# A change to a kernel

A Trainium2 kernel in raw Bass. Each change is traced through the code before it is run; then its result is given, and at the end why.

## The inputs

From the reference program:

~~~python
D_MODEL = 2048
BATCH = 1
SEQ = 512
DEPTH = 1
DEC_BATCH = 1
DEC_SEQ = 64
PAST_LEN = 128
CHUNK = 64
N_BRANCH = 3
BRANCH_W = 1024
POOL_WINDOWS = (2, 4, 8, 16)
N_POOL_GROUPS = 4
POOL_GROUP_W = BRANCH_W // N_POOL_GROUPS
POOL_STATE = 15
SB_HEADS = 8
SB_HEAD_DIM = BRANCH_W // SB_HEADS
SB_Q_BLOCK = 128
ML_HEADS = 4
ML_HEAD_DIM = BRANCH_W // ML_HEADS
F_BIAS_INIT = 3.0
RMS_EPS = 1e-6
NEG_BIG = -1e30
OFF_POOL = 0
OFF_SB_Q = OFF_POOL + BRANCH_W
OFF_SB_K = OFF_SB_Q + BRANCH_W
OFF_SB_V = OFF_SB_K + BRANCH_W
OFF_ML_Q = OFF_SB_V + BRANCH_W
OFF_ML_K = OFF_ML_Q + BRANCH_W
OFF_ML_V = OFF_ML_K + BRANCH_W
OFF_ML_O = OFF_ML_V + BRANCH_W
OFF_ML_I = OFF_ML_O + BRANCH_W
OFF_ML_F = OFF_ML_I + ML_HEADS
OFF_Z = OFF_ML_F + ML_HEADS
OFF_GATE = OFF_Z + N_BRANCH * BRANCH_W
IN_COLS = OFF_GATE + N_BRANCH * D_MODEL
kernel_name = "hybrid_pool_stickbreak_mlstm_stream_step"
_drawn_inputs = setup_inputs
def setup_inputs(seed: int = 0) -> dict:
    key = jax.random.key(seed)
    ks = jax.random.split(key, 20)
    nrm = jax.random.normal
    f32 = jnp.float32
    x_prompt = nrm(ks[0], (BATCH, SEQ, D_MODEL), f32)
    x_sample = nrm(ks[1], (DEC_BATCH, DEC_SEQ, D_MODEL), f32)
    cache_sb_k = nrm(ks[2], (DEPTH, DEC_BATCH, PAST_LEN, SB_HEADS, SB_HEAD_DIM), f32)
    cache_sb_v = nrm(ks[3], (DEPTH, DEC_BATCH, PAST_LEN, SB_HEADS, SB_HEAD_DIM), f32)
    state_pool = nrm(ks[4], (DEPTH, DEC_BATCH, POOL_STATE, BRANCH_W), f32)
    state_ml_c = 0.1 * nrm(ks[5], (DEPTH, DEC_BATCH, ML_HEADS, ML_HEAD_DIM, ML_HEAD_DIM), f32)
    state_ml_n = 0.1 * nrm(ks[6], (DEPTH, DEC_BATCH, ML_HEADS, ML_HEAD_DIM), f32)
    state_ml_m = 0.5 * nrm(ks[7], (DEPTH, DEC_BATCH, ML_HEADS), f32)
    g_pre = 1.0 + 0.05 * nrm(ks[8], (DEPTH, D_MODEL), f32)
    w_in = nrm(ks[9], (DEPTH, D_MODEL, IN_COLS), f32) * (D_MODEL ** -0.5)
    b_if = jnp.stack([0.1 * nrm(ks[10], (DEPTH, ML_HEADS), f32),
                      F_BIAS_INIT + 0.1 * nrm(ks[11], (DEPTH, ML_HEADS), f32)], axis=1)
    w_pool = nrm(ks[12], (DEPTH, N_POOL_GROUPS, POOL_GROUP_W, POOL_GROUP_W), f32) * (POOL_GROUP_W ** -0.5)
    pool_scale = 1.0 + 0.1 * nrm(ks[13], (DEPTH, BRANCH_W), f32)
    ml_hnorm = 1.0 + 0.05 * nrm(ks[14], (DEPTH, BRANCH_W), f32)
    w_branch = nrm(ks[15], (DEPTH, N_BRANCH, BRANCH_W, D_MODEL), f32) * (BRANCH_W ** -0.5)
    w_out = nrm(ks[16], (DEPTH, D_MODEL, D_MODEL), f32) * (D_MODEL ** -0.5)
    g_post = 1.0 + 0.05 * nrm(ks[17], (DEPTH, D_MODEL), f32)
    return {"x_prompt": x_prompt, "x_sample": x_sample,
            "cache_sb_k": cache_sb_k, "cache_sb_v": cache_sb_v, "state_pool": state_pool,
            "state_ml_c": state_ml_c, "state_ml_n": state_ml_n, "state_ml_m": state_ml_m,
            "g_pre": g_pre, "w_in": w_in, "b_if": b_if, "w_pool": w_pool, "pool_scale": pool_scale,
            "ml_hnorm": ml_hnorm, "w_branch": w_branch, "w_out": w_out, "g_post": g_post}
def setup_inputs(seed=0):
    import zlib
    import numpy as np
    out = dict(_drawn_inputs(seed))
    spreads = {}
    factors = {'cache_sb_k': 2.772, 'state_ml_n': 48.375, 'state_ml_m': 3.163, 'ml_hnorm': 3.575}
    for name, (base, spread) in spreads.items():
        noise = np.random.default_rng([zlib.crc32(name.encode()), seed]).standard_normal(out[name].shape)
        drawn = base * np.exp(spread * noise) if base else spread * noise
        out[name] = jnp.asarray(drawn.astype(out[name].dtype))
    for name, factor in factors.items():
        out[name] = (out[name] * factor).astype(out[name].dtype)
    return out
~~~

## The kernel

This version passes the check below. Parts that the changes do not touch are left out, as marked.

~~~python
import concourse.bass as bass
from concourse import mybir
from contextlib import ExitStack
F32 = mybir.dt.float32
F32R = mybir.dt.float32r
ALU = mybir.AluOpType
ACT = mybir.ActivationFunctionType
AXX = mybir.AxisListType.X
P = 128
D = 2048
KD = D // P
W = 1024
KW = W // P
TP, TS = 512, 64
T = TP + TS
# ... lines 16 to 18 left out
MLH, MDH = 4, 256
MC = MDH // P
# ... lines 21 to 24 left out
NBR = 3
# ... lines 26 to 29 left out
NT = TP // P
NB = NT + 1
# ... lines 32 to 36 left out
ML_IT, ML_HALVES, ML_TILES = MLH, 20, 10
# ... lines 38 to 46 left out
SB_W = 1408
# ... lines 48 to 69 left out
class Steps:
    def __init__(self, eng, sem):
        self.eng, self.sem, self.base, self.i, self.per, self.k = eng, sem, 0, 0, 0, 0
# ... lines 73 to 77 left out
    def link(self, ins):
        self.k += 1
        ins.then_inc(self.sem, 1)
        self.eng.wait_ge(self.sem, self.i * self.per + (self.base + self.k))
def hybrid_layer(nc, x_prompt, x_sample, cache_sb_k, cache_sb_v, state_pool, state_ml_c, state_ml_n,
# ... lines 83 to 94 left out
    xp_v = x_prompt.rearrange("a (m p) d -> p (a m) d", p=P)
# ... lines 96 to 104 left out
    gated_dram = nc.dram_tensor("gated_scratch", (2 * NBR * KW * P, T), F32R, kind="Internal").ap()
    rows_dram = nc.dram_tensor("rows_scratch", (2, MLH * T), F32, kind="Internal").ap()
    gated_v = gated_dram.rearrange("(s k p) t -> p s k t", s=2, p=P)
    ctx = ExitStack()
    with ctx:
        def sb(name, shape, dt=F32, where=ctx):
            return where.enter_context(nc.sbuf_tensor(name, shape, dt))
        def sem(name):
            return ctx.enter_context(nc.semaphore(name))
        x_hi = sb("x_hi", [P, KD, T], F32R)
        x_lo = sb("x_lo", [P, KD, T], F32R)
        raw = sb("raw", [P, RAW, HK, P])
        w_hi = sb("w_hi", [P, RING, HK, P], F32R)
# ... lines 118 to 125 stand in the diff
        with ExitStack() as e:
# ... lines 127 to 146 stand in the diff
                pooled = sb("pooled", [P, 2, T], where=e2)
                first = sb("first", [P, PST + 1], where=e2)
                inv_cnt = sb("inv_cnt", [P, PST + 1], where=e2)
                wp = sb("wp", [P, 1, 2, 2 * P], where=e2)
                spool = sb("spool", [PST, W], where=e2)
                pool_row = sb("pool_row", [PST, 4 * P], where=e2)
                state_row = sb("state_row", [P, KW, PST + 1], where=e2)
                if_rows = sb("if_rows", [2 * MLH, T], where=e2)
                softp = sb("softp", [2 * MLH, T], where=e2)
                lf = sb("lf", [2 * MLH, T], where=e2)
                fsel = sb("fsel", [MLH, T], where=e2)
                fcum = sb("fcum", [MLH, T], where=e2)
                arow = sb("arow", [MLH, T], where=e2)
                grow = sb("grow", [MLH, T], where=e2)
                frow = sb("frow", [MLH, T], where=e2)
            mask = sb("mask", [P, MASK_W], where=e)
            XA = sb("XA", [P, SB_W], where=e)
            qT = sb("qT", [P, MC, T], where=e)
            kT = sb("kT", [P, MC, T], where=e)
            vT = sb("vT", [P, MC, T], where=e)
# ... lines 167 to 172 stand in the diff
                past_v = sb("past_v", [P, P], where=e2)
            with ExitStack() as e2:
                mk_tok = sb("mk_tok", [P, NB, MDH], where=e2)
                mv_tok = sb("mv_tok", [P, NB, MDH + 1], where=e2)
                c0 = sb("c0", [P, MC, MDH], where=e2)
                og = sb("og", [P, MC, T], where=e2)
                num = sb("num", [P, MC, T], where=e2)
                den = sb("den", [P, T], where=e2)
                qw = sb("qw", [P, MC, TS], where=e2)
                n0b = sb("n0b", [P, MC, P], where=e2)
                n_out = sb("n_out", [P, 2, MLH * MC], where=e2)
# ... lines 184 to 189 stand in the diff
        with ExitStack() as e:
            x_again = sb("x_again", [P, NB, D], where=e)
            y_tok = sb("y_tok", [P, NB, D], where=e)
            yT = sb("yT", [P, T], where=e)
            ysq = sb("ysq", [P, NB, P], where=e)
            ysums = sb("ysums", [P, NB, KD], where=e)
            gpost_b = sb("gpost_b", [P, D], where=e)
        ROWS = 2 * MLH
        ss_x, rs_x = small[:, 0:NB], small[:, NB:2 * NB]
        ss_y, rs_y = small[:, 10:10 + NB], small[:, 15:15 + NB]
        bif, m0row = small[0:ROWS, 20:21], small[0:MLH, 21:22]
        pp = ctx.enter_context(nc.psum_tensor("pp", [P, 4, 512], F32))
        M = ctx.enter_context(nc.psum_tensor("M", [P, 4 * 512], F32))
# ... lines 203 to 206 left out
        def evacuated(eng, t):
            eng.wait_ge(psum_free[t.base % 2], t.count(2))
        w_loaded = [sem(f"w_loaded{r}") for r in range(RAW)]
        w_hi_ready, w_lo_ready, w_used = sem("w_hi_ready"), sem("w_lo_ready"), sem("w_used")
# ... lines 211 to 217 stand in the diff
        sig_ready, dabs_ready = sem("sig_ready"), sem("dabs_ready")
        g_ready, ghi_ready, glo_ready, g_stored = sem("g_ready"), sem("ghi_ready"), sem("glo_ready"), sem("g_stored")
        spool_loaded, sptr_done, sptr_copied = sem("spool_loaded"), sem("sptr_done"), sem("sptr_copied")
        wp_loaded, pooled_ready, wpool_done = sem("wp_loaded"), sem("pooled_ready"), sem("wpool_done")
        urow_copied, urow_stored = sem("urow_copied"), sem("urow_stored")
        past_k_loaded, past_v_loaded = sem("past_k_loaded"), sem("past_v_loaded")
# ... lines 224 to 229 stand in the diff
        gate_loads, m_stored, rows_stored = sem("gate_loads"), sem("m_stored"), sem("rows_stored")
        c0_loaded, mktr_done, mktok_ready, kw_ready = sem("c0_loaded"), sem("mktr_done"), sem("mktok_ready"), sem("kw_ready")
        D_ready, W_ready, Wm_ready = sem("D_ready"), sem("W_ready"), sem("Wm_ready")
        scores_done, sw_ready, mvtr_done, mvtok_ready = sem("scores_done"), sem("sw_ready"), sem("mvtr_done"), sem("mvtok_ready")
        num_done, num_ready, squares_ready = sem("num_done"), sem("num_ready"), sem("squares_ready")
# ... lines 235 to 241 stand in the diff
        @block.sync
        def _(sp):
            def load(n, src):
                if n.base >= RAW:
# ... lines 246 to 248 left out
            def load_tile(n, col):
                load(n, w_in_v[:, 0:HK, bass.ds(col, P)])
                load(n + 1, w_in_v[:, HK:2 * HK, bass.ds(col, P)])
            for m in range(NT):
                sp.dma_start(xt[:, m, :], xp_v[:, m, :]).then_inc(x_loaded[m], 16)
                if m == 0:
                    sp.dma_start(gpre_b[:, :], g_pre[0, :].partition_broadcast(P)).then_inc(gain_loaded, 16)
            sp.dma_start(xt[0:TS, NT, :], x_sample[0, :, :]).then_inc(x_loaded[NT], 16)
            load_tile(At(0), OFF_MI)
            with sp.Fori(0, POOL_IT) as g:
# ... lines 259 to 283 left out
            for m in range(NB):
# ... lines 285 to 287 left out
                else:
                    sp.dma_start(y_sample[0, :, :], y_tok[0:TS, m, :]).then_inc(y_stored, 16)
            sp.wait_ge(y_stored, 16 * NB)
        @block.tensor
        def _(pe):
# ... lines 293 to 312 left out
            pe.sem_inc(wpool_done, 1)
            pe.wait_ge(consts_ready, 4)
# ... lines 315 to 323 left out
            pe.wait_ge(xlo_done, 4 * NB)
# ... lines 325 to 357 left out
            def head(i, is_first):
# ... lines 359 to 370 left out
                if is_first:
# ... lines 372 to 374 left out
                transposes([(M[:, j * P:(j + 1) * P], kT[:, 0, TOKEN0[j]:TOKEN0[j] + P]) for j in range(NB)]
                           + [(M[:, NB * P:(NB + 1) * P], past_k[:, :])]).then_inc(ktr_done, 1)
# ... lines 377 to 380 left out
                pe.wait_ge(g_ready, i + 8)
                for kb, col, w, q0 in SB_BLOCKS:
                    keys = k_tok[:, NB * P:(NB + 1) * P] if kb == "past" else kT[:, 0, TOKEN0[kb]:TOKEN0[kb] + P]
                    m = nc.tensor.matmul(M[:, col:col + w], keys, qT[:, 0, q0:q0 + w], start=True, stop=True)
# ... lines 385 to 400 stand in the diff
            head(0, True)
            with pe.Fori(1, SB_IT) as i:
                head(i, False)
            tile(At(H_ML), At(T_ML))
            weigh_values(SB_IT - 1)
            def ml_head(i, is_first):
                n, t = At(H_ML, i, ML_HALVES), At(T_ML, i, ML_TILES)
                for c in range(1 if is_first else 0, 5):
# ... lines 409 to 413 left out
                transposes([(M[:, MDH * j + P * c:MDH * j + P * (c + 1)], kT[:, c, TOKEN0[j]:TOKEN0[j] + P])
                            for j in range(NB) for c in range(MC)]).then_inc(mktr_done, 1)
                tile(n + 10, t + 5)
                pe.wait_ge(mktok_ready, i + 1)
                for kb, col, w, q0 in ML_BLOCKS:
# ... lines 419 to 426 left out
                transposes([(M[:, MDH * j + P * c:MDH * j + P * (c + 1)], vT[:, c, TOKEN0[j]:TOKEN0[j] + P])
                            for j in range(NB) for c in range(MC)]).then_inc(mvtr_done, 1)
# ... lines 429 to 453 left out
                pe.wait_ge(ssq_read, i + 1)
# ... lines 455 to 464 left out
            with pe.Fori(0, NBR) as b:
                with pe.Fori(0, 4) as dd:
                    it = b * 4 + dd
                    n, t = At(H_MG, it, MG_HALVES), At(T_MG, it, MG_TILES)
                    for j in (0, 2):
                        for c in range(2):
                            tile(n + (3 * j + 2 * c), t + (2 * j + c))
                        if j == 0:
                            pe.wait_ge(gt_loaded, b * 32 + 32)
                        for c in range(2):
                            half(n + (3 * j + 4 + c), t + (2 * j + 2 + c), gt_hi, gt_lo, 0, True, True)
            def to_tokens(t, nr, is_first):
# ... lines 477 to 479 left out
                at = 1024 * (nr.base % 2)
                transposes([(M[:, at + P * m:at + P * (m + 1)], yT[:, m * P:(m + 1) * P]) for m in range(NT)]
                           + [(M[0:TS, at + 512:at + 640], yT[:, TP:T])]).then_inc(ytr_done, 1)
            def out_tiles(d, is_first):
# ... lines 484 to 486 left out
                for j in range(2):
                    for s in range(2):
                        if is_first and j == 0:
                            pe.wait_ge(mlo_ready, HK * (s + 1))
# ... lines 491 to 493 left out
            pe.wait_ge(state_ready, MLH + 1)
# ... lines 495 to 499 left out
        def _(act):
# ... lines 501 to 513 left out
            def gated_hi(k):
                act.wait_ge(g_ready, k)
                if not (isinstance(k, int) and k == 1):
                    act.wait_ge(g_stored, (k - 1) * 32)
                nc.scalar.activation(g_hi[:, :], gated[:, :], ACT.Copy).then_inc(ghi_ready, 1)
# ... lines 519 to 528 left out
            def x_parts(m):
                rows = P if m < NT else TS
                for q in range(4):
                    act.wait_ge(xtr_done, 4 * m + q + 1)
                    nc.scalar.activation(x_hi[:, 4 * q:4 * q + 4, m * P:m * P + rows],
                                         M[:, 512 * q:512 * (q + 1)].rearrange("p (j r) -> p j r", j=4)[:, :, 0:rows],
                                         ACT.Copy).then_inc(xhi_done, 1)
            act.wait_ge(small_cleared, 1)
# ... lines 537 to 574 left out
            def head(i, is_first):
# ... lines 576 to 578 left out
                if not is_first:
                    gated_hi(i + 8)
                split2(n + 4)
                if is_first:
                    act.wait_ge(gate_dve, 4)
                    nc.scalar.activation(EM[:, :, :], EM[:, :, :], ACT.Exp, scale=-1.0).then_inc(gate_act, 1)
                    nc.scalar.activation(wend[:, :, :], wend[:, :, :], ACT.Exp).then_inc(gate_act, 1)
                    nc.scalar.activation(decay[:, :], decay[:, :], ACT.Exp).then_inc(gate_act, 1)
                    nc.scalar.activation(wi[:, :, :], wi[:, :, :], ACT.Exp, scale=-1.0).then_inc(gate_act, 1)
                split2(n + 6)
                act.wait_ge(zs_ready, i + 1)
                steps.link(nc.scalar.activation(XB[:, :], XA[:, :], ACT.Abs))
# ... lines 591 to 596 stand in the diff
                nc.scalar.activation(XB[:, :], XA[:, :], ACT.Exp).then_inc(a_ready, 1)
            head(0, True)
            with act.Fori(1, SB_IT) as i:
                head(i, False)
# ... lines 601 to 603 left out
            with act.Fori(0, ML_IT) as i:
# ... lines 605 to 622 left out
                act.wait_ge(dmax_ready, i + 1)
# ... lines 624 to 627 left out
                act.wait_ge(ssq_read, i + 1)
# ... lines 629 to 632 left out
            def merge_tiles(it, is_first, is_last):
                n, t = At(H_MG, it, MG_HALVES), At(T_MG, it, MG_TILES)
                for j in (0, 2):
# ... lines 636 to 643 left out
                    if is_last and j == 2:
                        act.wait_ge(branch_done, (NBR - 1) * KD - 2)
                        merged_hi(0, KD - 2)
            def merged_hi(k0, k1):
                for k in range(k0, k1):
                    nc.scalar.activation(x_hi[:, k, :], merged[:, k, :], ACT.Copy).then_inc(mhi_ready, 1)
            act.wait_ge(state_ready, MLH + 1)
            act.wait_ge(g_stored, 32 * NBR * KW)
# ... lines 652 to 655 left out
            act.wait_ge(branch_done, (NBR - 1) * KD)
            merged_hi(KD - 2, KD)
            def squares(nr, is_first):
# ... lines 659 to 661 left out
                for m in range(NB):
                    rows = P if m < NT else TS
                    at = 1024 * (nr.base % 2) + P * m
# ... lines 665 to 681 left out
        def _(dve):
            steps = Steps(dve, dve_steps)
            def split_lo(n):
                dve.wait_ge(w_hi_ready, n.value(1))
                nc.vector.tensor_tensor(w_lo[:, n.base % RING, :, :], raw[:, n.base % RAW, :, :],
                                        w_hi[:, n.base % RING, :, :].bitcast(F32), ALU.subtract).then_inc(w_lo_ready, 1)
# ... lines 688 to 690 left out
            def read_tile(out, n_last, t, scale=None):
                dve.wait_ge(w_used, n_last.value(1))
                if scale is None:
# ... lines 694 to 700 left out
            def gated_lo(k):
                dve.wait_ge(ghi_ready, k)
                nc.vector.tensor_tensor(g_lo[:, :], gated[:, :], g_hi[:, :].bitcast(F32), ALU.subtract
                                        ).then_inc(glo_ready, 1)
# ... lines 705 to 710 stand in the diff
                                        ).then_inc(ms_ready, 1)
            def normalise(m):
                rows = P if m < NT else TS
                dve.wait_ge(root_x_ready, m + 1)
                steps.link(nc.vector.reciprocal(rs_x[:, m:m + 1], rs_x[:, m:m + 1]))
                if m == 0:
                    dve.wait_ge(gain_loaded, 16)
                nc.vector.scalar_tensor_tensor(xt[0:rows, m, :], xt[0:rows, m, :], rs_x[0:rows, m:m + 1],
                                               gpre_b[0:rows, :], ALU.mult, ALU.mult).then_inc(xs_ready, 1)
            def x_parts(m):
                rows = P if m < NT else TS
                for q in range(4):
                    dve.wait_ge(xhi_done, 4 * m + q + 1)
                    nc.vector.tensor_tensor(x_lo[:, 4 * q:4 * q + 4, m * P:m * P + rows],
                                            M[:, 512 * q:512 * (q + 1)].rearrange("p (j r) -> p j r", j=4)[:, :, 0:rows],
                                            x_hi[:, 4 * q:4 * q + 4, m * P:m * P + rows].bitcast(F32),
                                            ALU.subtract).then_inc(xlo_done, 1)
# ... lines 728 to 747 left out
            dve.wait_ge(vectors_loaded, 16 * VECTORS)
# ... lines 749 to 758 left out
            nc.vector.tensor_copy(state_row[:, :, 1:PST + 1],
                                  M[:, 0:16 * KW].rearrange("p (k s) -> p k s", k=KW)[:, :, 0:PST]).then_inc(sptr_copied, 1)
# ... lines 761 to 779 left out
            for g in range(POOL_IT):
                n, t = At(H_POOL + g * POOL_HALVES), At(T_POOL + g * POOL_TILES)
                w = WINDOWS[g]
                for c in range(2):
# ... lines 784 to 790 left out
                    nc.vector.tensor_copy(u[:, b:b + TS], src[:, 1, TP - TH:TH]).then_inc(psum_free[(t + c).base % 2], 1)
                    evacuated(dve, t + c)
                    steps.begin(0, w.bit_length())
                    at, src, lo = 0, u, 0
                    for s in range(w.bit_length() - 1):
                        lo += 1 << s
                        dst = sums[:, at, :]
                        steps.link(nc.vector.tensor_tensor(dst[:, lo:UW], src[:, lo:UW], src[:, lo - (1 << s):UW - (1 << s)], ALU.add))
                        src, at = dst, 1 - at
# ... lines 800 to 804 left out
                    nc.vector.scalar_tensor_tensor(pooled[:, c, TP:T], src[:, b:b + TS], 1.0 / w, u[:, b:b + TS],
                                                   ALU.mult, ALU.subtract).then_inc(pooled_ready, 1)
# ... lines 807 to 814 left out
                for c in range(2):
# ... lines 816 to 820 left out
                    nc.vector.scalar_tensor_tensor(two(gated[:, :]), mixed, pscale[:, 2 * g + c:2 * g + c + 1],
                                                   two(silu[:, c, :]), ALU.mult, ALU.mult).then_inc(g_ready, 1)
# ... lines 823 to 834 left out
            def head(i, is_first):
# ... lines 836 to 839 left out
                if not is_first:
                    gate_head(i + 8)
                split2(n + 4)
                if is_first:
                    gate_columns()
                dve.wait_ge(ktr_done, i + 1)
                if not is_first:
                    dve.wait_ge(k_stored, i * 32)
                nc.vector.tensor_copy(k_tok[:, :], M[:, 0:(NB + 1) * P]).then_inc(ktok_ready, 1)
                read_tile(qT[:, 0, :], n + 3, t + 1, DH ** -0.5)
                split2(n + 6)
                dve.wait_ge(z_done, i + 1)
                nc.vector.tensor_copy(XA[:, :], M[:, 0:SB_W]).then_inc(zs_ready, 1)
                read_tile(vT[:, 0, :], n + 5, t + 2)
# ... lines 854 to 859 stand in the diff
                    dve.wait_ge(v_stored, i * 32)
                nc.vector.tensor_copy(v_tok[:, :], M[:, SB_W:SB_W + NB * P]).then_inc(vtok_ready, 1)
                steps.link(nc.vector.tensor_tensor(XA[:, :], M[:, 0:SB_W], XA[:, :], ALU.add))
                nc.vector.tensor_scalar(XA[:, :], XA[:, :], 0.0, None, ALU.min).then_inc(s_ready, 1)
            def gate_columns():
                dve.wait_ge(gate_pe, 1)
                nc.vector.tensor_copy(acol[:, :, :].rearrange("p j h -> p (j h)"), M[:, 0:NB * MLH]).then_inc(gate_dve, 1)
                dve.wait_ge(gate_dve, 3)
                dve.wait_ge(gate_loads, 16 * GATE_LOADS)
                nc.vector.tensor_scalar(EM[:, :, :], EM[:, :, :], -EM_MAX, None, ALU.max)
                for h in range(MLH):
                    for lo, hi, tl in ((0, NT, TP - 1), (NT, NB, T - 1)):
                        nc.vector.tensor_scalar(wend[:, h, lo:hi], acol[:, lo:hi, h], G[:, h, tl:tl + 1], 0.0,
                                                ALU.subtract, ALU.min)
                    nc.vector.tensor_scalar(decay[:, h:h + 1], m0b[:, h:h + 1], G[:, h, T - 1:T], None, ALU.subtract)
                    i = nc.vector.tensor_scalar(wi[:, h, :], G[:, h, TP:T], m0b[:, h:h + 1], None, ALU.subtract)
# ... lines 876 to 891 left out
            def ml_head(i, is_first):
# ... lines 893 to 909 left out
                nc.vector.tensor_copy(mk_tok[:, :, :].rearrange("p j d -> p (j d)"), M[:, 0:NB * MDH]).then_inc(mktok_ready, 1)
# ... lines 911 to 922 left out
                dve.wait_ge(states_out, i + 1)
# ... lines 924 to 934 left out
                nc.vector.tensor_copy(den[:, TP:T], M[:, 1536 + MC * TS:1536 + (MC + 1) * TS]).then_inc(num_ready, 1)
                split2(n + 18)
                dve.wait_ge(dabs_ready, i + 1)
                nc.vector.scalar_tensor_tensor(den[:, :], den[:, :], DEN_MIN, EM[:, bass.ds(i, 1), :].rearrange("p a t -> p (a t)"),
                                               ALU.max, ALU.max).then_inc(dmax_ready, 1)
# ... lines 940 to 944 left out
                nc.vector.scalar_tensor_tensor(two(den[:, :]), M[:, 0:1024].rearrange("p (b t) -> p b t", b=2)[:, :, 0:TH],
                                               1.0 / MDH, two(den[:, :]), ALU.mult, ALU.add).then_inc(ssq_read, 1)
# ... lines 947 to 952 left out
                for c in range(MC):
                    steps.link(nc.vector.tensor_tensor(num[:, c, :], num[:, c, :], den[:, :], ALU.mult))
                    nc.vector.scalar_tensor_tensor(gated[:, :], num[:, c, :], hnorm[:, bass.ds(i * MC + c, 1)],
                                                   silu[:, c, :], ALU.mult, ALU.mult).then_inc(g_ready, 1)
# ... lines 957 to 993 left out
            def merged_lo(k0, k1):
                for k in range(k0, k1):
                    dve.wait_ge(mhi_ready, k + 1)
                    nc.vector.tensor_tensor(x_lo[:, k, :], merged[:, k, :], x_hi[:, k, :].bitcast(F32), ALU.subtract
                                            ).then_inc(mlo_ready, 1)
            merge_tiles(0, 0, True, is_first=True)
            with dve.Fori(1, 4) as dd:
                merge_tiles(dd, dd, True)
            with dve.Fori(0, 4) as dd:
                merge_tiles(dd + 4, dd, False)
            with dve.Fori(0, 3) as dd:
                merge_tiles(dd + 4 * (NBR - 1), dd, False)
            merge_tiles(MG_IT - 1, 3, False, is_last=True)
            merged_lo(KD - 2, KD)
            steps.begin(0, 1)
            steps.link(nc.vector.memset(ysums[:, :, :], 1.0))
            steps.end(1)
            def read_y(nr):
                if not (isinstance(nr.i, int) and nr.base == 0):
                    dve.wait_ge(ytr_done, nr.value())
                read_tile(yT[:, :], At(H_OUT + 2 * nr.base + 1, nr.i, 2 * nr.per), At(T_OUT + nr.base, nr.i, nr.per))
            def scale_y(nr):
                dve.wait_ge(ytr_done, nr.value(1))
                for m in range(NB):
                    rows = P if m < NT else TS
                    at = 1024 * (nr.base % 2) + P * m
                    cols = bass.ds(nr.value() * P, P)
                    last = nc.vector.tensor_tensor(y_tok[0:rows, m, cols], M[0:rows, at:at + P], gpost_b[0:rows, cols],
                                                   ALU.mult)
                last.then_inc(yg_ready, 1)
# ... lines 1024 to 1030 stand in the diff
                n, nr = At(H_OUT + 6, d, OUT_HALVES), At(1, d, OUT_TILES)
                for j in range(2):
                    split2(n + 2 * j)
                    scale_y(nr + j)
                    read_y(nr + (j + 1))
            split2(At(H_OUT + 2 * KD - 2))
            for nr in range(KD - 3, KD):
                scale_y(At(nr))
                if nr < KD - 1:
                    read_y(At(nr + 1))
            dve.wait_ge(ysq_done, KD)
            steps.begin(0, 2)
# ... lines 1043 to 1048 stand in the diff
                rows = P if m < NT else TS
                nc.vector.scalar_tensor_tensor(y_tok[0:rows, m, :], y_tok[0:rows, m, :], rs_y[0:rows, m:m + 1],
                                               x_again[0:rows, m, :], ALU.mult, ALU.add).then_inc(yout_ready, 1)
        @block.gpsimd
        def _(pool):
            steps = Steps(pool, pool_steps)
            def own_wait():
                pool.sem_inc(pool_turns, 1)
            pool.sem_inc(states_out, 1)
# ... lines 1058 to 1061 left out
            assert len(vectors) == VECTORS
            for dst, src in vectors:
                pool.dma_start(dst, src, allow_slow_non_contiguous=True).then_inc(vectors_loaded, 16)
            steps.begin(0, 2)
            steps.link(nc.gpsimd.memset(ident[:, :], 0.0))
# ... lines 1067 to 1075 stand in the diff
                steps.begin(0, 1 + len(MASK_KEYS) + 1)
                steps.link(nc.gpsimd.memset(mask[:, :], 1.0))
                for j, kb in enumerate(MASK_KEYS):
                    c, w = (j * P, P) if kb < NT else (j * P, TS)
                    steps.link(nc.gpsimd.affine_select(mask[:, c:c + w], mask[:, c:c + w], pattern=[[1, w]],
                                                       compare_op=ALU.is_gt if strict else ALU.is_ge, fill=0.0,
                                                       base=0 if kb < NT else TS, channel_multiplier=-1))
                steps.link(nc.gpsimd.affine_select(mask[:, c:c + w], mask[:, c:c + w], pattern=[[0, w]],
                                                   compare_op=ALU.is_ge, fill=0.0, base=-TS, channel_multiplier=1))
                steps.end(1)
            def apply_mask(X, masked):
                for col, c, w in masked:
                    i = nc.gpsimd.tensor_tensor(X[:, col:col + w], X[:, col:col + w], mask[:, c:c + w], ALU.mult)
                return i
            def store_gated(k, tile_nr):
                pool.wait_ge(glo_ready, k)
                for s, src in enumerate((g_hi, g_lo)):
                    pool.dma_start(gated_v[:, s, bass.ds(tile_nr, 1), :].rearrange("p a t -> p (a t)"), src[:, :]
                                   ).then_inc(g_stored, 16)
            pool.wait_ge(xlo_done, 4 * NB)
            pool.dma_start(spool[:, :], state_pool[0, 0, :, :]).then_inc(spool_loaded, 16)
            def load_wp(g):
                pool.wait_ge(wpool_done, g + 1)
                pool.dma_start(wp[:, :, :, :], w_pool_v[:, bass.ds(g, 1), :, :]).then_inc(wp_loaded, 16)
            load_wp(0)
            pool.dma_start(m0b[:, :], state_ml_m[0, 0, :].partition_broadcast(P)).then_inc(gate_loads, 16)
            pool.dma_start(n0[:, :], n0_v, allow_slow_non_contiguous=True).then_inc(gate_loads, 16)
            pool.wait_ge(gate_dve, 1)
            pool.dma_start(fsel[:, :], lf[MLH:ROWS, :]).then_inc(fsel_loaded, 16)
            pool.wait_ge(gate_dve, 2)
            for s, row in enumerate((grow, frow)):
                pool.dma_start(rows_dram[s, :].rearrange("(h t) -> h t", h=MLH), row[:, :]).then_inc(rows_stored, 16)
# ... lines 1108 to 1130 left out
            def head(i, is_first):
                if not is_first:
                    pool.wait_ge(ktr_done, i * 1)
                pool.dma_start(past_k[:, :], past_k_v[:, bass.ds(i * P, P)]).then_inc(past_k_loaded, 16)
                if not is_first:
                    store_gated(i + 8, i + 7)
                pool.dma_start(past_v[:, :], past_v_v[:, bass.ds(i * P, P)]).then_inc(past_v_loaded, 16)
                pool.wait_ge(ktok_ready, i + 1)
                own_wait()
                pool.dma_start(pk_v[:, :, bass.ds(i * P, P)], k_tok[:, 0:NT * P].rearrange("p (m d) -> p m d", m=NT)
                               ).then_inc(k_stored, 16)
                pool.dma_start(sk_v[:, bass.ds(i * P, P)], k_tok[TS:P, NT * P:NB * P]).then_inc(k_stored, 16)
                pool.wait_ge(L_ready, i + 1)
                apply_mask(XC, SB_MASKED).then_inc(Lm_ready, 1)
                pool.wait_ge(a_ready, i + 1)
                apply_mask(XB, SB_MASKED).then_inc(am_ready, 1)
                pool.dma_start(pv_v[:, :, bass.ds(i * P, P)], v_tok[:, P:NB * P].rearrange("p (m d) -> p m d", m=NT)
                               ).then_inc(v_stored, 16)
                pool.dma_start(sv_v[:, bass.ds(i * P, P)], v_tok[TS:P, 0:P]).then_inc(v_stored, 16)
            head(0, True)
            with pool.Fori(1, SB_IT) as i:
                head(i, False)
            store_gated(16, 15)
            pool.wait_ge(av_done, SB_IT)
# ... lines 1155 to 1165 stand in the diff
                own_wait()
# ... lines 1167 to 1190 stand in the diff
         (1, 1, MLH, MDH), (1, 1, MLH), (1, 1, TS, SBH, DH), (1, 1, TS, SBH, DH), (1, 1, PST, W),
         (1, 1, MLH, MDH, MDH), (1, 1, MLH, MDH), (1, 1, MLH)]
def kernel(**inputs):
    import numpy as _np
# ... lines 1195 to 1203 left out
    for i, shape in enumerate(_OUTS):
# ... lines 1205 to 1208 left out
~~~

## The check

Each version is built for the chip and then run in the instruction-level simulator with its race detector on. The run must end, and the outputs must be finite and agree with the reference within bounds. A version can fail by a data race, a semaphore race, a deadlock, NaN or inf, wrong values, a read of memory that it has not written, or a refusal by the build. The simulator fills memory that was never written with NaN and refuses most reads of bytes that still belong to an earlier tile.

## Change 1, to the kernel above

~~~diff
--- before.py
+++ after.py
@@ -118,8 +118,8 @@
         w_lo = sb("w_lo", [P, RING, HK, P], F32R)
         ident = sb("ident", [P, P])
         ones = sb("ones", [P, P])
-        negones = sb("negones", [P, P])
-        negtri = sb("negtri", [P, P])
+        negones = sb("negones", [P, P], F32R)
+        negtri = sb("negtri", [P, P], F32R)
         small = sb("small", [P, 24])
         hnorm = sb("hnorm", [P, KW])
         pscale = sb("pscale", [P, KW])
@@ -127,20 +127,22 @@
             xt = sb("xt", [P, NB, D], where=e)
             gpre_b = sb("gpre_b", [P, D], where=e)
             junk = sb("junk", [P, D], where=e)
+            negones_f = sb("negones_f", [P, P], where=e)
+            negtri_f = sb("negtri_f", [P, P], where=e)
         with ExitStack() as e:
             g_hi = sb("g_hi", [P, T], F32R, where=e)
             g_lo = sb("g_lo", [P, T], F32R, where=e)
             sig = sb("sig", [P, T], where=e)
             gated = sb("gated", [P, T], where=e)
-            G = sb("G", [P, MLH, T], where=e)
-            EM = sb("EM", [P, MLH, T], where=e)
+            silu = sb("silu", [P, 2, T], where=e)
             wi = sb("wi", [P, MLH, TS], where=e)
             acol = sb("acol", [P, NB, MLH], where=e)
             wend = sb("wend", [P, MLH, NB], where=e)
             m0b = sb("m0b", [P, MLH], where=e)
             decay = sb("decay", [P, MLH], where=e)
             n0 = sb("n0", [P, MLH * MC], where=e)
-            silu = sb("silu", [P, 2, T], where=e)
+            G = sb("G", [P, MLH, T], where=e)
+            EM = sb("EM", [P, MLH, T], where=e)
             with ExitStack() as e2:
                 U = sb("U", [P, 2, UW], where=e2)
                 sums = sb("sums", [P, 2, UW], where=e2)
@@ -167,6 +169,8 @@
             XB = sb("XB", [P, SB_W], where=e)
             with ExitStack() as e2:
                 XC = sb("XC", [P, SB_W], where=e2)
+                XC_hi = sb("XC_hi", [P, SB_W], F32R, where=e2)
+                XC_lo = sb("XC_lo", [P, SB_W], F32R, where=e2)
                 k_tok = sb("k_tok", [P, (NB + 1) * P], where=e2)
                 v_tok = sb("v_tok", [P, NB * P], where=e2)
                 past_k = sb("past_k", [P, P], where=e2)
@@ -184,6 +188,8 @@
         with ExitStack() as e:
             gsig = sb("gsig", [P, 2, T], where=e)
             term = sb("term", [P, 2, T], where=e)
+            under = MLH * TS + 2 * NB * MLH + 2 * MLH + MLH * MC
+            sb("beside", [P, 2 * T + under], where=e)
             gt_hi = sb("gt_hi", [P, KW, T], F32R, where=e)
             gt_lo = sb("gt_lo", [P, KW, T], F32R, where=e)
             merged = sb("merged", [P, KD, T], where=e)
@@ -211,7 +217,7 @@
         psum_free = [sem("psum_free0"), sem("psum_free1")]
         dve_steps, act_steps, pool_steps = sem("dve_steps"), sem("act_steps"), sem("pool_steps")
         x_loaded = [sem(f"x_loaded{m}") for m in range(NB)]
-        gain_loaded, vectors_loaded, consts_ready, small_cleared = sem("gain_loaded"), sem("vectors_loaded"), sem("consts_ready"), sem("small_cleared")
+        gain_loaded, vectors_loaded, consts_ready, signs_ready, small_cleared = sem("gain_loaded"), sem("vectors_loaded"), sem("consts_ready"), sem("signs_ready"), sem("small_cleared")
         sq_done, ms_ready, root_x_ready = sem("sq_done"), sem("ms_ready"), sem("root_x_ready")
         xs_ready, xtr_done, xhi_done, xlo_done = sem("xs_ready"), sem("xtr_done"), sem("xhi_done"), sem("xlo_done")
         pool_turns, states_out = sem("pool_turns"), sem("states_out")
@@ -224,6 +230,7 @@
         ktr_done, ktok_ready, k_stored = sem("ktr_done"), sem("ktok_ready"), sem("k_stored")
         z_done, zs_ready, soft_ready = sem("z_done"), sem("zs_ready"), sem("soft_ready")
         L_ready, Lm_ready, after_done = sem("L_ready"), sem("Lm_ready"), sem("after_done")
+        xchi_ready, xclo_ready = sem("xchi_ready"), sem("xclo_ready")
         vtok_ready, v_stored, s_ready = sem("vtok_ready"), sem("v_stored"), sem("s_ready")
         a_ready, am_ready, av_done = sem("a_ready"), sem("am_ready"), sem("av_done")
         gate_dve, gate_act, gate_pe, fsel_loaded = sem("gate_dve"), sem("gate_act"), sem("gate_pe"), sem("fsel_loaded")
@@ -235,7 +242,8 @@
         dmax_ready, dsq_ready, ssq_done, ssq_read, root_ready = sem("dmax_ready"), sem("dsq_ready"), sem("ssq_done"), sem("ssq_read"), sem("root_ready")
         state_done, state_ready, state_stored, n_stored = sem("state_done"), sem("state_ready"), sem("state_stored"), sem("n_stored")
         gt_loaded, merged_free, branch_done = sem("gt_loaded"), sem("merged_free"), sem("branch_done")
-        mhi_ready, mlo_ready, late_loads = sem("mhi_ready"), sem("mlo_ready"), sem("late_loads")
+        mhi_ready, mlo_ready = sem("mhi_ready"), sem("mlo_ready")
+        gain_y_loaded, x_again_loaded = sem("gain_y_loaded"), sem("x_again_loaded")
         ytr_done, yg_ready, ysq_done = sem("ytr_done"), sem("yg_ready"), sem("ysq_done")
         yms_ready, root_y_ready, yout_ready, y_stored = sem("yms_ready"), sem("root_y_ready"), sem("yout_ready"), sem("y_stored")
         block = ctx.enter_context(nc.Block())
@@ -385,16 +393,18 @@
                 m.then_inc(z_done, 1)
                 half(n + 5, t + 2, x_hi, x_lo, HK, False, True)
                 tile(n + 6, t + 3)
-                pe.wait_ge(Lm_ready, i + 1)
+                pe.wait_ge(xclo_ready, i + 1)
                 evacuated(pe, t + 2)
+                if is_first:
+                    pe.wait_ge(signs_ready, 2)
                 at = {kb: (col, w, q0) for kb, col, w, q0 in SB_BLOCKS}
                 for kb, col, w, q0 in SB_BLOCKS:
                     later = [4] if kb == "past" else [x for x in range(NT) if kb < x] if kb < NT else []
-                    nc.tensor.matmul(M[:, col:col + w], negtri[:, :], XC[:, col:col + w], start=True, stop=not later)
-                    for x in later:
-                        c2, w2, q2 = at[x]
-                        nc.tensor.matmul(M[:, col + q2 - q0:col + q2 - q0 + w2], negones[:, :], XC[:, c2:c2 + w2],
-                                         start=False, stop=x == later[-1])
+                    terms = [(negtri, col, w, q0)] + [(negones, *at[x]) for x in later]
+                    for x, (signs, c2, w2, q2) in enumerate(terms):
+                        for part in (XC_hi, XC_lo):
+                            nc.tensor.matmul(M[:, col + q2 - q0:col + q2 - q0 + w2], signs[:, :], part[:, c2:c2 + w2],
+                                             start=x == 0 and part is XC_hi, stop=x == len(terms) - 1 and part is XC_lo)
                 transposes([(M[:, SB_W:SB_W + P], vT[:, 0, TOKEN0[4]:TOKEN0[4] + P])]
                            + [(M[:, 1536 + j * P:1536 + (j + 1) * P], vT[:, 0, TOKEN0[j]:TOKEN0[j] + P])
                               for j in range(NT)]).then_inc(after_done, 1)
@@ -591,6 +601,8 @@
                 steps.link(nc.scalar.activation(XB[:, :], XB[:, :], ACT.Exp, scale=-1.0))
                 nc.scalar.activation(XB[:, :], XB[:, :], ACT.Ln, bias=1.0).then_inc(soft_ready, 1)
                 split2(n + 8)
+                act.wait_ge(Lm_ready, i + 1)
+                nc.scalar.activation(XC_hi[:, :], XC[:, :], ACT.Copy).then_inc(xchi_ready, 1)
                 evacuated(act, t + (-1))
                 sigmoid_for_dve(n + 7, t + 3)
                 act.wait_ge(s_ready, i + 1)
@@ -705,6 +717,9 @@
             nc.vector.memset(small[:, 0:20], 1.0).then_inc(small_cleared, 1)
             dve.sem_inc(urow_copied, 1)
             dve.sem_inc(state_ready, 1)
+            dve.wait_ge(consts_ready, 4)
+            nc.vector.tensor_copy(negones[:, :], negones_f[:, :]).then_inc(signs_ready, 1)
+            nc.vector.tensor_copy(negtri[:, :], negtri_f[:, :]).then_inc(signs_ready, 1)
             def mean_square(m):
                 dve.wait_ge(sq_done, m + 1)
                 nc.vector.tensor_scalar(ss_x[:, m:m + 1], ss_x[:, m:m + 1], 1.0 / D, EPS, ALU.mult, ALU.add
@@ -854,6 +869,8 @@
                 dve.wait_ge(soft_ready, i + 1)
                 nc.vector.scalar_tensor_tensor(XC[:, :], XA[:, :], 0.0, XB[:, :], ALU.max, ALU.add).then_inc(L_ready, 1)
                 split2(n + 8)
+                dve.wait_ge(xchi_ready, i + 1)
+                nc.vector.tensor_tensor(XC_lo[:, :], XC[:, :], XC_hi[:, :].bitcast(F32), ALU.subtract).then_inc(xclo_ready, 1)
                 silu_tile(silu[:, 0, :], t + 3, i + 9)
                 dve.wait_ge(after_done, i + 1)
                 if not is_first:
@@ -1024,7 +1041,7 @@
             split2(At(H_OUT + 2))
             read_y(At(0))
             split2(At(H_OUT + 4))
-            dve.wait_ge(late_loads, 16 * 3)
+            dve.wait_ge(gain_y_loaded, 16)
             scale_y(At(0))
             read_y(At(1))
             with dve.Fori(0, OUT_IT - 2) as d:
@@ -1043,6 +1060,7 @@
             steps.link(nc.vector.tensor_reduce(ss_y, ysums[:, :, :], AXX, ALU.add))
             nc.vector.tensor_scalar(ss_y, ss_y, 1.0 / D, EPS, ALU.mult, ALU.add).then_inc(yms_ready, 1)
             dve.wait_ge(root_y_ready, 1)
+            dve.wait_ge(x_again_loaded, 32)
             steps.link(nc.vector.reciprocal(rs_y, rs_y))
             steps.end(1)
             for m in range(NB):
@@ -1067,9 +1085,9 @@
             nc.gpsimd.affine_select(ident[:, :], ident[:, :], pattern=[[-1, P]], compare_op=ALU.not_equal, fill=1.0,
                                     base=0, channel_multiplier=1).then_inc(consts_ready, 1)
             nc.gpsimd.memset(ones[:, :], 1.0).then_inc(consts_ready, 1)
-            nc.gpsimd.memset(negones[:, :], -1.0).then_inc(consts_ready, 1)
-            steps.link(nc.gpsimd.memset(negtri[:, :], -1.0))
-            nc.gpsimd.affine_select(negtri[:, :], negtri[:, :], pattern=[[-1, P]], compare_op=ALU.is_ge, fill=0.0,
+            nc.gpsimd.memset(negones_f[:, :], -1.0).then_inc(consts_ready, 1)
+            steps.link(nc.gpsimd.memset(negtri_f[:, :], -1.0))
+            nc.gpsimd.affine_select(negtri_f[:, :], negtri_f[:, :], pattern=[[-1, P]], compare_op=ALU.is_ge, fill=0.0,
                                     base=0, channel_multiplier=1).then_inc(consts_ready, 1)
             steps.end(1)
             def build_mask(strict):
@@ -1155,11 +1173,19 @@
             pool.wait_ge(k_stored, 32 * SB_IT)
             pool.wait_ge(v_stored, 32 * SB_IT)
             build_mask(False)
-            with pool.Fori(0, ML_IT) as i:
+            def load_gated(s, b):
+                pool.dma_start((gt_hi, gt_lo)[s][:, :, :], gated_v[:, s, bass.ds(b * KW, KW), :]).then_inc(gt_loaded, 16)
+            def ml_head(i, is_last):
                 pool.wait_ge(state_ready, i + 1)
                 pool.dma_start(c0[:, :, :], c0_v[:, i, :, :]).then_inc(c0_loaded, 16)
                 pool.wait_ge(W_ready, i + 1)
                 apply_mask(XA, ML_MASKED).then_inc(Wm_ready, 1)
+                if is_last:
+                    pool.wait_ge(g_stored, 32 * KW)
+                    pool.wait_ge(dmax_ready, MLH)
+                    load_gated(0, 0)
+                    pool.wait_ge(ssq_read, MLH)
+                    load_gated(1, 0)
                 store_gated(i * 2 + 17, i * 2 + 16)
                 store_gated(i * 2 + 18, i * 2 + 17)
                 pool.wait_ge(state_ready, i + 2)
@@ -1167,24 +1193,26 @@
                 for s, dst in enumerate((p_c_v, s_c_v)):
                     pool.dma_start(dst[:, i, :, :], XB[:, s * MC * MDH:(s + 1) * MC * MDH].rearrange("p (c v) -> p c v", c=MC)
                                    ).then_inc(state_stored, 16)
-                pool.wait_ge(state_stored, i * 32 + 32)
-                pool.sem_inc(states_out, 1)
-            pool.wait_ge(g_stored, 32 * NBR * KW)
-            def load_branch(b):
-                for s, dst in enumerate((gt_hi, gt_lo)):
-                    pool.dma_start(dst[:, :, :], gated_v[:, s, bass.ds(b * KW, KW), :]).then_inc(gt_loaded, 16)
-            load_branch(0)
+                if not is_last:
+                    pool.wait_ge(state_stored, i * 32 + 32)
+                    pool.sem_inc(states_out, 1)
+            with pool.Fori(0, ML_IT - 1) as i:
+                ml_head(i, False)
+            ml_head(ML_IT - 1, True)
             pool.dma_start(p_n_v, n_out[:, 0, :], allow_slow_non_contiguous=True).then_inc(n_stored, 16)
             pool.dma_start(s_n_v, n_out[:, 1, :], allow_slow_non_contiguous=True).then_inc(n_stored, 16)
             pool.wait_ge(n_stored, 32)
+            pool.wait_ge(state_stored, 32 * ML_IT)
             pool.sem_inc(merged_free, 1)
-            pool.dma_start(gpost_b[:, :], g_post[0, :].partition_broadcast(P)).then_inc(late_loads, 16)
+            pool.wait_ge(g_stored, 32 * NBR * KW)
             with pool.Fori(1, NBR) as b:
                 pool.wait_ge(w_used, b * (4 * MG_HALVES) + H_MG)
-                load_branch(b)
+                for s in range(2):
+                    load_gated(s, b)
             pool.wait_ge(mlo_ready, KD)
-            pool.dma_start(x_again[:, 0:NT, :], xp_v).then_inc(late_loads, 16)
-            pool.dma_start(x_again[0:TS, NT, :], x_sample[0, :, :]).then_inc(late_loads, 16)
+            pool.dma_start(gpost_b[:, :], g_post[0, :].partition_broadcast(P)).then_inc(gain_y_loaded, 16)
+            pool.dma_start(x_again[:, 0:NT, :], xp_v).then_inc(x_again_loaded, 16)
+            pool.dma_start(x_again[0:TS, NT, :], x_sample[0, :, :]).then_inc(x_again_loaded, 16)
 _INS = ["x_prompt", "x_sample", "cache_sb_k", "cache_sb_v", "state_pool", "state_ml_c", "state_ml_n", "state_ml_m",
         "g_pre", "w_in", "b_if", "w_pool", "pool_scale", "ml_hnorm", "w_branch", "w_out", "g_post"]
 _OUTS = [(1, TP, D), (1, TS, D), (1, 1, TP, SBH, DH), (1, 1, TP, SBH, DH), (1, 1, PST, W), (1, 1, MLH, MDH, MDH),
~~~

### Trace

1. Hunks in order.
- `negones`, `negtri` become F32R.
- New `negones_f`, `negtri_f` in the scope of `xt`, after `junk`.
- `silu` moves before `wi`; `G`, `EM` move after `n0`.
- New `XC_hi`, `XC_lo` (F32R, `SB_W` wide).
- `beside` pad before `gt_hi`.
- New semaphores `signs_ready`, `xchi_ready`, `xclo_ready`; `late_loads` splits into `gain_y_loaded`, `x_again_loaded`.
- PE: waits `xclo_ready`, `signs_ready`; each term becomes two matmuls into `M`.
- ACT: `XC` to `XC_hi`.
- DVE: constant copies, `XC_lo`, two late waits.
- Pool: constants built in the `_f` tiles; last ML head peeled, branch 0 loaded early; `gpost_b` load moved later.

2. Constants. Pool writes `negones_f` and `negtri_f` with the third and fourth `consts_ready` increments. DVE reads them after `dve.wait_ge(consts_ready, 4)`, the full count. Can a later scope overwrite those bytes first? The first pool-phase load follows `pool.wait_ge(xlo_done, 4 * NB)`, and `xlo_done` comes from DVE instructions queued behind the two copies; the Trainium skill (PSUM — Partial Sum Buffer) gives VectorE's queue as strict FIFO. PE reads the F32R constants after `signs_ready` 2, the total. `normalise` still advances, since the Pool constants wait on no DVE semaphore in the printed lines.

3. The hi/lo chain for head i: DVE writes `XC` (`L_ready`), Pool masks it (`Lm_ready`), ACT waits `Lm_ready` i+1 and writes `XC_hi`, DVE waits `xchi_ready` i+1 and writes `XC_lo`, PE waits `xclo_ready` i+1. Head 0 uses value 1, head 1 value 2; each semaphore has one producer. Can head i+1 overwrite `XC_hi` while PE reads head i? ACT's write follows `Lm_ready` i+2, `L_ready`, `soft_ready`, `zs_ready`, `z_done` i+2, which a later PE matmul raises; matmuls complete in program order. `XC_lo` follows `xchi_ready` i+2 likewise. A cycle? ACT runs `split2(n + 8)` before its new wait; `L_ready` precedes DVE's `split2(n + 8)`; PE's `tile(n + 6, t + 3)` needs splits n+6, n+7, issued earlier on both. Pool reaches `apply_mask(XC)` before `a_ready`. No wait points backward.

4. Matmul flags. The order of column ranges is unchanged: first term with `start=True` on `XC_hi`, then `XC_lo` onto the same columns, whose bits are set, then the `negones` terms on sub-ranges of the block. Each block finishes before the next `start`. Both operands are F32R, written by DVE or ACT, the producers used for `x_hi`, `x_lo`; -1 and 0 are exact. Moving widths are multiples of 64 (`TS`, `P`) as far as `SB_W` = 1408 shows; `SB_BLOCKS` is left out.

5. Space, bytes per partition. Fixed: `x_hi`, `x_lo` 36864 each; `raw`, `w_hi`, `w_lo` depend on `RAW`, `RING`, left out. Merge scope: 4·2304 + `beside` + 2·18432 + `merged` 36864. `under` = 256+40+8+8 = 312, so `beside` = 1464·4 = 5856; total 88800 unpadded. Output scope: 2·40960 + 2304 + 2560 + 320 + 8192 = 95296, unchanged and larger. The `xt` scope grows to 58368. The attention scope: 32/… is formed as head part 15072, `G`+`EM` 18432, giving 33504; then the pool scope or `mask`, `XA` 5632, `qT`,`kT`,`vT` 13824, `XB` 5632 → 58592 plus `mask`; SB part 3·5632 + 3072 + 2560 + 1024 = 23552 → about 82000 plus `mask`. The ML part: 5120+5140+2048+4608·2+2304+512+1024+64 = 25428, larger than the SB part. The peak does not move, as far as the printed sizes show.

6. Aliasing of the early loads, offsets from the scope base. Attention scope: `g_hi`, `g_lo`, `sig`, `gated` 0–9216, `silu` 9216–13824, small tiles 1248 bytes to 15072, `G` 15072–24288, `EM` 24288–33504. Merge scope: `gsig`, `term` 0–9216, `beside` to 15072, `gt_hi` 15072–33504, `gt_lo` 33504–51936. So `gt_hi` covers `G`+`EM`; `gt_lo` covers `mask`, `XA`, `qT`, `kT` and possibly `vT`: with `mask` at 576 columns, `XA` 35808–41440, `qT` to 46048, `kT` to 50656, `vT` beyond. Alignment padding: `wi` 1024, `acol` 80, `wend` 80, `m0b` 16, `decay` 16, `n0` 32. If the allocator pads each tile, `G` starts later than `gt_hi`, which would then cover `n0` or `decay`; the Trainium skill does not say what raw allocation pads to.

7. `load_gated(0, 0)` follows `dmax_ready` 4, raised by DVE's last `EM` read. `G` feeds the weights before `W_ready`, which Pool waited at i+1 = 4, and `gate_columns`. Other `G`, `decay`, `wend`, `n0` reads in `ml_head` are left out. `load_gated(1, 0)` follows `ssq_read` 4. `mask` and `XA` are last touched on Pool by `apply_mask`, ordered onward via `Wm_ready`. Are `qT`, `kT`, `vT` dead? The `kT` and `vT` transposes and the score matmuls precede PE's sum-of-squares matmul, which `ssq_read` follows; PE's `wait_ge(ssq_read, i + 1)` comes after them. The state matmuls after it are left out; `mk_tok`, `mv_tok` lie above 58592, and `XB` (state output) above `vT`, outside `gt_lo`. Deadlock check: `dmax_ready` and `ssq_read` of head 3 precede its `g_ready` increments, so they do not need `store_gated(23, 22)`.

8. `pool.wait_ge(g_stored, 32 * KW)` = 256 guards the DRAM read of tiles 0–7. By then 22 stores are issued, value up to 704, so 256 is an intermediate count of a shared DMA semaphore. The Trainium skill (DMA: Bandwidth & Descriptors) warns that such counts can be filled by later transfers. Here store k+1 waits `glo_ready`, after `gated_hi(k+1)` waited `g_stored` k·32. Store 9 is therefore issued only after 256 was observed, and 256 is met by stores 1–8 alone. ACT itself waits that value at k = 9.

9. `gt_loaded`: PE waits 32 for b = 0 after both loads; b = 1 loads follow `w_used`, so 64 and 96 are unambiguous. Branch 1 and 2 reads follow `g_stored` 768.

10. Removed `states_out` increment for head 3. One initial increment plus heads 0–2 gives 4; DVE's last printed wait is i+1 = 4. `merged_free` now follows `n_stored` 32 and `state_stored` 128, covering `merged` (51936–88800) over `XB` and `n_out`. It no longer follows `g_stored` 768; `g_hi`, `g_lo` lie under `gsig`, written by ACT after its own `g_stored` 768 wait, and `term` sits over `sig`, `gated`.

11. `gpost_b` lies at 87104–95296, now overlapping `merged` up to 88800. The load follows `mlo_ready` 16, which follows DVE's and ACT's last `merged` reads, so the move closes that overlap. `x_again` (0–40960) keeps the same wait. `scale_y` waits `gain_y_loaded` 16; `x_again` is read after `x_again_loaded` 32. `y_tok` writes over `merged` follow `merged_lo` on DVE.

12. Weighing. No printed line yields a certain fault. The riskiest new access is the early write of `gt_hi`/`gt_lo` over live ML-phase tiles, closed by `pool.wait_ge(dmax_ready, MLH)` and `pool.wait_ge(ssq_read, MLH)`; if it fails, a data race is the likely form, with a build refusal of the float32r matmuls second. The forecast is a pass.

Verdict before the run: it passes the check (chance of passing: 62 in 100).

### Result

The version read memory that it had not written, or went out of bounds.

~~~text
RuntimeError: Attempt to read data for sbuf tensor n0 (id: 33) accessed memory that's potentially conflicting with
  - gt_hi (line 111, 
~~~

## Trying a fix

Step 6 already found this as its padding case. The message names `n0` (id 33) and `gt_hi`; it is cut after "line 111, ", the helper line in `sb` that allocates a tensor. With likely 32-byte padding `n0` ends at 15136, yet the single `beside` still ends at 15072. The repair has to repeat each small tile's padding.

~~~diff
--- before.py
+++ after.py
@@ -189,6 +189,7 @@
             gsig = sb("gsig", [P, 2, T], where=e)
             term = sb("term", [P, 2, T], where=e)
-            under = MLH * TS + 2 * NB * MLH + 2 * MLH + MLH * MC
-            sb("beside", [P, 2 * T + under], where=e)
+            sb("beside", [P, 2, T], where=e)
+            for at, width in enumerate((MLH * TS, NB * MLH, MLH * NB, MLH, MLH, MLH * MC)):
+                sb(f"beside{at}", [P, width], where=e)
             gt_hi = sb("gt_hi", [P, KW, T], F32R, where=e)
             gt_lo = sb("gt_lo", [P, KW, T], F32R, where=e)
~~~

The pads now repeat `silu`, `wi`, `acol`, `wend`, `m0b`, `decay` and `n0` one by one, so `gt_hi` starts where `G` starts under any per-tile padding. `merged` moves up by about 64 bytes, and its scope stays below the 95296 of the output scope. The remaining risk is a late reader of `G`, `qT`, `kT` or `vT` in left-out lines, which the first message could have hidden. The waits on `dmax_ready` and `ssq_read` make that less likely. Chance of passing: 85 in 100.

The patched version failed with a data race.

~~~text
RaceCondition: Single-core race (core 0)
WRITE(ysums) without proper synchronization with prior op READ(merged) which is DVE instruction #910, but this WRITE is only synchronized with DVE instructions through #908.
Prior Instruction I-7884 : DVE TensorTensor wait:S[mhi_ready]>=16 out=[dt.float32r@x_lo_set+8640:[[9216, 128], [1, 576]]] in=[dt.float32@merged_set+8640:[[9216, 128], [1, 576]], dt.float32@x_hi_set+8640:[[9216, 128], [1, 576]]] op=AluOpType.subtract  update:S[mlo_ready]++1
Current Instruction I-7885 : DVE Memset out=[dt.float32@ysums_set:[[80, 128], [1, 80]]] mode=Const constant=1065353216  update:S[dve_steps]++1
~~~

### A second try, on top of the first

The first fault is gone and one that it hid now shows. The message sets the write of `ysums` (I-7885, the DVE memset) against the read of `merged` by I-7884, the last `merged_lo` subtraction, which is DVE instruction #910; the memset is synchronized only through #908. By the sizes in step 5, `ysums` lies at 86784–87104. The last tile of `merged` began at 86496 with change 1 and begins at 86560 with the exact pads, so both versions overlap it. Before change 1 `merged` ended at 82944; the line `sb("beside", ...)` set this off. Queue order alone is no completion wait. The repair has to make DVE wait for its own last `mlo_ready`, 16 or `KD`, before the memset. That also covers the later writes of `yT` and `y_tok` over `merged`.

~~~diff
--- before.py
+++ after.py
@@ -1025,4 +1025,5 @@
             merged_lo(KD - 2, KD)
             steps.begin(0, 1)
+            dve.wait_ge(mlo_ready, KD)
             steps.link(nc.vector.memset(ysums[:, :, :], 1.0))
             steps.end(1)
~~~

The sixteenth `mlo_ready` increment belongs to the very read that the message names, so the memset follows it. That count is the total and needs nothing later, so no deadlock arises. ACT's reads of `merged` are covered by `mhi_ready` 16, and `gpost_b` by Pool's own wait. The run got through the early loads to instruction 7885, which speaks for them; a left-out write in the output phase remains the risk. Chance of passing: 87 in 100.

The patched version passed the check.

The run confirms the two patches together; neither was tested alone to a pass, and the patched version was not run on a chip. They cure both faults: `gt_hi` starts on `G` at 15136, and the memset waits for the read that the race named. The early branch 0 loads stay. Given up are 64 bytes of scope space and any overlap of the memset with the last subtraction in `merged_lo`. The 32-byte rounding, and with it the offset 15136, is an inference: the refusal shows only that rounding to 16 bytes would be too little. The first try's "under any per-tile padding" is too wide: `gsig` and `term` mirror four tiles in two, which matches at 32 bytes but would not at 512.

## Why change 1 failed

A filler must take as many bytes as the tiles it mirrors, each rounded up as the allocator rounds it. The line that reads `n0` after the early load is left out, so that such a read exists is taken from the message. Before the change `gt_hi` was loaded only after the ML loop's `state_stored` waits and `pool.wait_ge(g_stored, 32 * NBR * KW)`.

For the second fault, the check wants a completion wait or an explicit drain even between these two DVE instructions, which touch the same bytes. Before the change the two tiles lay apart. Here a write follows a read on one in-order queue, and no run shows that a chip would go wrong without the added wait.

A chip has the same addresses, so gated data would replace `n0` if the DMA landed before its last read (not run).

The trace in hindsight. Step 6 named the first cause: "If the allocator pads each tile, `G` starts later than `gt_hi`, which would then cover `n0` or `decay`". It left the question open, and step 12 dropped it, calling the early write "closed by `pool.wait_ge(dmax_ready, MLH)`". That closure assumed the unpadded layout. Step 12's "No printed line yields a certain fault" is false as well: the sizes, the last `merged_lo` and the `ysums` memset with no wait between them are all printed. The printed sizes 80, 80, 16 and 16 are not multiples of 32, and one padded recount gives a 64-byte overlap.

Corrections: the attention scope's 15072 in steps 5 and 6 is 15136; `G` spans 15136–24352, `EM` ends at 33568, and later offsets of that scope shift by 64. The merge scope's offsets in step 6 are right for the failing version, so its "`gt_hi` covers `G`+`EM`" is false: `gt_hi` covers `decay`, `n0`, `G` and all but the last 64 bytes of `EM`, which fall under `gt_lo`.

Step 11 checked `gpost_b`, `x_again` and `y_tok` against `merged` but missed `ysums`, which hid the second fault. Step 7 does not show that the consumer of `XA` behind `Wm_ready` finishes before `ssq_read`; those lines are left out. Step 12 expected a data race from the early write of `gt_hi` and `gt_lo`, but that write met a refusal over bytes of another tile; the race came later, on `ysums`. The float32r matmuls it ranked second also stand in the patched version.

To carry over. When a filler tile positions one scope's tensor over a chosen tensor of another scope so that it can be loaded early, add up the offsets with each tile rounded as the allocator rounds it (32 bytes fits here). Then check every tile inside the resulting range against the waits before the load, and every tile of the next scope that the shifted tensors now reach, same-engine accesses included.
